# A change to a kernel

A Trainium2 kernel in raw Bass. Each change is traced through the code before it is run; then its result is given, and at the end why.

## The inputs

From the reference program:

~~~python
D_MODEL = 1024
BATCH = 1
SEQ = 2048
DEPTH = 1
DEC_BATCH = 8
DEC_SEQ = 8
PAST_LEN = 4096
PAGE_SIZE = 128
N_MIXERS = 4
W_GRP = D_MODEL // N_MIXERS
D_IN = 9 * W_GRP
LRU_HEADS = 4
LRU_HD = W_GRP // LRU_HEADS
LRU_CONV = 4
LRU_C = 8.0
SCONV_W = 3
S5_CH = 16
S5_GROUPS = W_GRP // S5_CH
S5_STATE = 64
ATT_HEADS = 4
HEAD_DIM = W_GRP // ATT_HEADS
PATTERNS = ((128, 1), (512, 4), (2048, 16))
MAX_WINDOW = 2048
Q_BLK = 128
REL_BUCKETS = 32
REL_MAX_DIST = 2048
N_GROUPS = 4
EXP_PER_GROUP = 8
N_EXPERTS = N_GROUPS * EXP_PER_GROUP
TOP_K = 2
D_EXPERT = 512
MOE_BLK = 128
EPS = 1e-6
NEG = -1e30
kernel_name = 'hybrid_parallel_groups_decode_step'
~~~

The reference program's inputs, by name, type and shape:

~~~text
x_prompt: float32 [1, 2048, 1024]
x_sample: float32 [8, 8, 1024]
c_prompt: float32 [1, 1024]
c_sample: float32 [8, 1024]
state_lru_h: float32 [1, 8, 256]
state_lru_conv: float32 [1, 8, 3, 256]
state_sconv: float32 [1, 8, 2, 256]
state_s5_re: float32 [1, 8, 16, 64]
state_s5_im: float32 [1, 8, 16, 64]
cache_win_k: float32 [1, 8, 2048, 4, 64]
cache_win_v: float32 [1, 8, 2048, 4, 64]
rel_bias: float32 [32, 4]
mod_w: float32 [1, 1024, 6144]
mod_b: float32 [1, 6144]
norm_mix: float32 [1, 1024]
norm_ffn: float32 [1, 1024]
w_in: float32 [1, 1024, 2304]
lru_conv_w: float32 [1, 4, 256]
lru_conv_b: float32 [1, 256]
lru_wa: float32 [1, 4, 64, 64]
lru_ba: float32 [1, 256]
lru_wx: float32 [1, 4, 64, 64]
lru_bx: float32 [1, 256]
lru_lambda: float32 [1, 256]
sconv_w: float32 [1, 3, 256]
s5_log_dt: float32 [1, 16]
s5_a_re: float32 [1, 16, 64]
s5_a_im: float32 [1, 16, 64]
s5_b_re: float32 [1, 16, 64, 16]
s5_b_im: float32 [1, 16, 64, 16]
s5_c_re: float32 [1, 16, 16, 64]
s5_c_im: float32 [1, 16, 16, 64]
s5_d: float32 [1, 256]
s5_glu_w: float32 [1, 256, 512]
s5_glu_b: float32 [1, 512]
q_norm: float32 [1, 64]
k_norm: float32 [1, 64]
out_norm: float32 [1, 1024]
w_out: float32 [1, 1024, 1024]
router_g_w: float32 [1, 1024, 4]
router_g_b: float32 [1, 4]
router_e_w: float32 [1, 1024, 32]
router_e_b: float32 [1, 32]
moe_w_gate: float32 [1, 32, 1024, 512]
moe_w_up: float32 [1, 32, 1024, 512]
moe_w_down: float32 [1, 32, 512, 1024]
~~~

## The kernel

This version passes the check below. Parts that the changes do not touch are left out, as marked.

~~~python
from contextlib import ExitStack
import numpy as np
import concourse.bass as bass
from concourse import mybir
F32 = mybir.dt.float32
I32 = mybir.dt.int32
ALU = mybir.AluOpType
ACT = mybir.ActivationFunctionType
AX = mybir.AxisListType
P = 128
D = 1024
KT = D // P
TP = 2048
NB, NS = 8, 8
T = TP + NB * NS
# ... lines 16 to 23 left out
GH = 8
# ... lines 25 to 39 left out
GRP, EPG, NE = 4, 8, 32
MOEB = 256
NBLK = (2 * T + NE * (MOEB - 1)) // MOEB
NSUB = 2 * NBLK
NSLOT = NBLK * MOEB
LAST = NBLK // 2 - 1
assert NBLK % 2 == 0
# ... lines 47 to 54 left out
SECOND = ["att_exp", "att_max", "att_o", "att_pT", "att_ptA", "att_ptV", "att_pv", "att_s", "comb_done", "dest_ready", "g_mm",
          "h2T_mm", "h2T_ready", "h2_ready", "h2_stored", "hT_mm", "hT_ready", "h_ready2", "lg_free", "lg_mm", "mrg_d",
          "mrg_e", "mrg_o", "mrg_sqrt", "mrg_ss", "odT_mm", "odT_ready", "prj_free", "prj_mm", "qb_ready",
          "route_const", "route_done", "rt_e", "rt_mm", "rt_oh", "rt_x", "silu", "smp_exp", "smp_max", "smp_o", "smp_pT",
          "smp_pt", "smp_pv", "smp_s", "tok_copied", "u_mm", "x1_ready", "x1_sqrt", "x1_ss", "x1_var", "xT_mm", "xtA", "xtV",
          "yA", "yV", "y_mm", "tab_mm", "tab_done",
# ... lines 61 to 69 left out
def build(nc, A, O):
    with ExitStack() as ctx:
        sems = {}
        def S(name):
            name = AGAIN.get(name, name)
            if name not in sems:
                sems[name] = ctx.enter_context(nc.semaphore(name))
            return sems[name]
        def linker(eng, name):
            count = [0]
            def link(ins):
                count[0] += 1
                ins.then_inc(S(name), 1)
                eng.wait_ge(S(name), count[0])
# ... lines 84 to 86 left out
        def take(n, at=None):
            if at is None:
# ... lines 89 to 92 left out
        bank = [ctx.enter_context(nc.psum_tensor(f"bank{i}", [P, 512], F32)) for i in range(8)]
# ... lines 94 to 100 left out
        def V(name, i=None):
            a, w = VCOLS[name]
            return vec[:, a:a + w] if i is None else vec[:, a + i:a + i + 1]
# ... lines 104 to 181 left out
        wg = take(2 * 4096).rearrange("p (s k n) -> p s k n", s=2, k=KT)
        wu = take(2 * 4096).rearrange("p (s k n) -> p s k n", s=2, k=KT)
        wd = take(2 * 4096).rearrange("p (s k n) -> p s k n", s=2, k=4)
        xg = take(2 * 1024).rearrange("p (s d) -> p s d", s=2)
        xgT = take(2 * 1024).rearrange("p (s k t) -> p s k t", s=2, k=KT)
        gs = take(512)
# ... lines 188 to 193 left out
        toks = take(NSUB).bitcast(I32)
        tokc = take(2).bitcast(I32)
        bexp = take(NBLK).bitcast(I32)
        used = take(NSUB).bitcast(I32)
        zero_i = take(NSUB).bitcast(I32)
# ... lines 199 to 203 left out
        blk0 = take(NSUB)
        zsum = take(NSUB)
        assert top[0] <= 53200, top[0]
        io_i = rs.rearrange("p n i e -> p (n i e)")[:, 0:32].bitcast(I32)
        blk_i = rs.rearrange("p n i e -> p (n i e)")[:, 32:32 + NSUB].bitcast(I32)
        cmpb = take(NSUB * 32, s5_at).rearrange("p (b e) -> p b e", b=NSUB)
        cmpc = take(NSUB * 32, s5_at + NSUB * 32).rearrange("p (b e) -> p b e", b=NSUB)
# ... lines 211 to 220 left out
        def dram(name, shape, dt=F32):
            return nc.dram_tensor(name, shape, dt).ap()
# ... lines 223 to 237 left out
        SCHEDULE = [("mod",), ("s5par",), ("norm1",), ("z", 0), ("z", 1), ("z", 2), ("z", 3), ("z", 4),
                    ("A", 0), ("z", 5), ("A", 1), ("z", 6), ("outA",), ("z", 7), ("s5prep", 0), ("z", 8), ("s5", 0), ("z", 9),
# ... lines 240 to 246 left out
        TILES = {"A": 10, "s5prep": 4, "s5": 16 + 4 + 1 + 8, "outA": 5, "outB": 5, "outC": 5, "glu": 20, "qkv": 1}
# ... lines 248 to 254 left out
        MIX = [s for s in SCHEDULE if s[0] in ("A", "B", "s5prep", "s5", "outA", "outB", "outC", "glu")]
        ORD = {s: i for i, s in enumerate(MIX)}
        OUTN = {s[0]: i + 1 for i, s in enumerate(s for s in MIX if s[0].startswith("out"))}
        ST_MIX, _n = {}, 0
        for s in MIX:
            _n += {"A": 64, "B": 32, "s5": 32}.get(s[0], 0)
            ST_MIX[s] = _n
        def run(steps):
            for step in SCHEDULE:
                f = steps.get(step[0])
                if f:
                    f(step, *step[1:])
        def barrier(eng):
            def f(step, n):
                eng.sem_inc(S("phase"), 1)
                eng.wait_ge(S("phase"), 5 * n)
                if n == 1:
                    if eng is nc.sync:
                        for name in FIRST[:len(SECOND)]:
                            eng.sem_clear(S(name))
                        eng.drain().then_inc(S("cleared"), 1)
                    eng.wait_ge(S("cleared"), 1)
                    eng.sem_inc(S("second_part"), 1)
# ... lines 278 to 283 stand in the diff
            BLOCKS.append((0, n, slice(n * QB, (n + 1) * QB), slice(k0 * QB, (n + 1) * QB), range(k0, n + 1)))
        for r in range(4):
            for n in range(4):
                BLOCKS.append((1, 4 * r + n, slice(r + 4 * QB * n, r + 4 * (QB * (n + 1) - 1) + 1, 4),
                               slice(r, r + 4 * (QB * (n + 1) - 1) + 1, 4), range(4 * r, 4 * r + n + 1)))
        NU = 4 * len(BLOCKS)
        block = ctx.enter_context(nc.Block())
        @block.sync
        def _(sp):
            def mod(step):
                sp.dma_start(vec, A["vec"]).then_inc(S("ld_vec"), 16)
                sp.dma_start(ident, A["ident"]).then_inc(S("ld_vec"), 16)
                sp.dma_start(jmat, A["jmat"]).then_inc(S("ld_vec"), 16)
                sp.dma_start(cT, A["cT"]).then_inc(S("ld_vec"), 16)
                sp.dma_start(modb[0:1, :], A["mod_b"]).then_inc(S("ld_vec"), 16)
                sp.dma_start(gatew, A["gatew"]).then_inc(S("ld_gatew"), 16)
                sp.dma_start(s5p[:, 0:3, :], A["s5p"]).then_inc(S("ld_s5"), 16)
                sp.dma_start(s5b, A["s5b"]).then_inc(S("ld_s5"), 16)
                for n in range(12):
                    if n >= 4:
                        sp.wait_ge(S("mod_mm"), n - 3)
                    sp.dma_start(modw[:, n % 4], A["mod_w"][n]).then_inc(S(f"ld_modw{n % 4}"), 16)
            def norm1(step):
                sp.wait_ge(S("mod_mm"), 12)
                for c, (t0, w) in enumerate(CHUNKS):
                    sp.dma_start(hT[:, :, t0:t0 + w], A["xT"][:, :, t0:t0 + w]).then_inc(S(f"ld_x{c}"), 16)
            def z(step, i):
                if i >= 3:
                    sp.wait_ge(S("z_mm"), 5 * (i - 2))
                sp.dma_start(wz[:, i % 3], A["w_z"][i]).then_inc(S(f"ld_wz{i % 3}"), 16)
                if i == 0:
                    sp.wait_ge(S("zero_ready"), 1)
                m = NSUB // 12
                dst = ye_d[i * m * P:(i + 1) * m * P].rearrange("(p n) (h d) -> p (n h) d", p=P, h=2)
                sp.dma_start(dst, zero.unsqueeze(1).broadcast_to([P, 2 * m, 512])).then_inc(S("st_zero_ye"), 16)
            def qkv(step, i):
                if i == 0:
# ... lines 321 to 323 left out
                    sp.dma_start(wqkv, A["w_qkv"]).then_inc(S("ld_qkvw"), 16)
                    sp.dma_start(gain, A["qk_gain"]).then_inc(S("ld_qkvw"), 16)
# ... lines 326 to 338 left out
            def tab(step):
                sp.dma_start(tabc[0:33], A["tabc"]).then_inc(S("ld_tab"), 16)
                sp.dma_start(rbx[0:33], A["rbx"]).then_inc(S("ld_tab"), 16)
# ... lines 342 to 350 left out
                for h in range(4):
                    sp.dma_start(t1[:, h, :], bass.AP(tensor=sk1_d.tensor, offset=h * P * L1 + 127, ap=[[L1 - 1, P], [1, 256]])).then_inc(S("ld_t1"), 16)
                    sp.dma_start(t2[:, h, :], bass.AP(tensor=sk2_d.tensor, offset=h * P * L2 + 127, ap=[[L2 - 1, P], [1, 512]])).then_inc(S("ld_t1"), 16)
                for b in range(4):
                    for h in range(4):
                        p0 = 32 * b + 8 * h
                        sp.dma_start(ts[p0:p0 + 8, :], bass.AP(tensor=sk3_d.tensor, offset=h * 8 * L3 + 7,
# ... lines 358 to 364 left out
                sp.dma_start(hsel, A["hsel"]).then_inc(S("ld_vn"), 16)
# ... lines 366 to 372 left out
            def smp(step):
                for hf in range(2):
                    for b in range(4 * hf, 4 * hf + 4):
                        if b >= 2:
                            sp.wait_ge(S("smp_s"), b - 1)
                        sp.dma_start(kc[:, b % 2], A["kc"][b]).then_inc(S(f"ld_kc{b % 2}"), 16)
                    for b in range(4 * hf, 4 * hf + 4):
                        if b >= 2:
                            sp.wait_ge(S("smp_pv"), b - 1)
                        sp.dma_start(vc[:, b % 2], A["vc"][b]).then_inc(S(f"ld_vc{b % 2}"), 16)
# ... lines 383 to 387 left out
            def rows_(step):
                sp.dma_start(wo, A["w_out"]).then_inc(S("ld_wo"), 16)
                sp.dma_start(rw, A["rw"]).then_inc(S("ld_wo"), 16)
                sp.dma_start(rb[0:1], A["rb"]).then_inc(S("ld_wo"), 16)
                sp.dma_start(nrow, A["nffn"].broadcast_to([P, D])).then_inc(S("ld_rows"), 16)
# ... lines 393 to 397 left out
            def mrg(step, i):
                r, t0 = rows(i), i * P
                if i >= 3:
                    sp.wait_ge(S("prj_mm"), 2 * (i - 2))
                sp.dma_start(mixl[:, i % 3, :, 0:r], mix_d[:, :, t0:t0 + r].rearrange("k p t -> p k t")).then_inc(S(f"ld_mix{i % 3}"), 16)
                if i >= 2:
                    sp.wait_ge(S("mrg_o"), i - 1)
                if i < NT - 1:
                    sp.dma_start(ma[:, i % 2].rearrange("p q h c -> p q (h c)"),
                                 att_d[:, t0:t0 + P].rearrange("q t c -> t q c")).then_inc(S(f"ld_ma{i % 2}"), 16)
                else:
                    for b in range(NB):
                        sp.dma_start(od[8 * b:8 * b + 8, i % 2].rearrange("p (h c) -> p h c", h=4),
                                     smp_d[b].rearrange("h s c -> s h c")).then_inc(S("ld_od"), 16)
                if i >= 2:
                    sp.wait_ge(S("x1_ready"), i - 1)
                sp.dma_start(xt[0:r, i % 2], A["x"][t0:t0 + r]).then_inc(S(f"ld_xt{i % 2}"), 16)
            def nrm(step, i):
                r, t0 = rows(i), i * P
                sp.wait_ge(S("h2_ready"), i + 1)
                sp.dma_start(x1_d[t0:t0 + r], x1[0:r, i % 2]).then_inc(S(f"st_x1{i % 2}"), 16)
                sp.dma_start(h2_d[t0:t0 + r], h2[0:r, i % 2]).then_inc(S(f"st_h2{i % 2}"), 16)
            def route(step):
                for q in range(2):
                    sp.wait_ge(S(f"st_x1{q}"), 16 * (9 - q))
                    sp.wait_ge(S(f"st_h2{q}"), 16 * (9 - q))
# ... lines 424 to 450 stand in the diff
                    if q == 0:
                        sp.dma_start(g2r[:, 0], mod_d[0:1, 5 * D:6 * D].broadcast_to([P, D])).then_inc(S("ld_g2"), 16)
                        for b in range(NB):
                            sp.dma_start(g2r[8 * b:8 * b + 8, 1], mod_d[1 + b:2 + b, 5 * D:6 * D].broadcast_to([8, D])).then_inc(S("ld_g2"), 16)
                    if q >= 4:
                        sp.wait_ge(S(f"st_out{q % 4}"), 16 * (q // 4))
                    sp.dma_start(cx[0:r, q % 4], x1_d[t0:t0 + r]).then_inc(S(f"ld_cx{q % 4}"), 16)
                    if q >= 2:
                        store(q - 2)
                store(NT - 2)
                store(NT - 1)
                for q in range(4):
                    sp.wait_ge(S(f"st_out{q}"), 16 * len(range(q, NT, 4)))
            def store(q):
                r, t0 = rows(q), q * P
                sp.wait_ge(S("comb_done"), q + 1)
                sp.dma_start(O["y"][t0:t0 + r], cx[0:r, q % 4]).then_inc(S(f"st_out{q % 4}"), 16)
            run({"mod": mod, "norm1": norm1, "z": z, "qkv": qkv, "bar": bar, "tab": tab, "att": att, "smp": smp, "rows": rows_,
                 "mrg": mrg, "nrm": nrm, "route": route, "moe": moe, "comb": comb})
        @block.gpsimd
        def _(pool):
            link = linker(pool, "pool_own")
            link(pool.memset(zero, 0.0))
# ... lines 474 to 515 left out
            def s5(step, j):
# ... lines 517 to 522 left out
                pool.dma_start(hb[:, :, NCP:NC], A["s5_0"][:, GH * j:GH * j + GH]).then_inc(S("ld_u"), 16)
# ... lines 524 to 531 left out
            def glu(step):
                begin(step)
                pool.dma_start(buf[6][:, 0:1024], A["glu_w"]).then_inc(S("ld_glu"), 16)
# ... lines 535 to 542 left out
                    pool.dma_start(mix_d[row + j], buf[3 + j][:, 0:T]).then_inc(S("st_mixd"), 16)
            def bar(step, n):
                if n == 1:
                    pool.wait_ge(S("st_mix"), 16 * 16)
                    pool.wait_ge(S("st_mixd"), 16 * 6)
                barrier(pool)(step, n)
            def route(step):
                link(pool.memset(zero_i, 0))
                link(pool.iota(tids, pattern=[[P, NT]], base=0, channel_multiplier=1))
                link(pool.iota(io_i, pattern=[[1, 32]], base=-64, channel_multiplier=0))
                link(pool.iota(blk_i, pattern=[[P, NSUB]], base=0, channel_multiplier=0))
                link(pool.memset(tri, 1.0))
                link(pool.affine_select(out=tri, in_=tri, compare_op=ALU.is_gt, fill=0.0, base=0, pattern=[[1, P]], channel_multiplier=-1))
                pool.dma_start(tok_d.rearrange("(p b) o -> p (b o)", p=P), zero_i).then_inc(S("st_zero"), 16)
                pool.sem_inc(S("route_const"), 1)
                pool.wait_ge(S("st_zero"), 16)
                pool.wait_ge(S("dest_ready"), 1)
                for i in range(NT):
                    r = rows(i)
                    for k in range(2):
                        pool.indirect_dma_start(out=tok_d, out_offset=bass.IndirectOffsetOnAxis(ap=dest[0:r, i, k:k + 1], axis=0),
                                                in_=tids[0:r, i:i + 1], in_offset=None).then_inc(S("st_tok"), 16)
                pool.wait_ge(S("st_tok"), 16 * 2 * NT)
# ... lines 566 to 587 stand in the diff
                    if q >= 4:
                        pool.wait_ge(S("comb_done"), q - 3)
                    for k in range(2):
                        pool.indirect_dma_start(out=cy[0:r, q % 4, k], out_offset=None, in_=ye_d,
                                                in_offset=bass.IndirectOffsetOnAxis(ap=dest[0:r, q, k:k + 1], axis=0)).then_inc(S(f"ld_cy{q % 4}"), 16)
            run({"A": lru, "B": sconv, "s5prep": s5prep, "s5": s5, "glu": glu, "outA": out, "outB": out, "outC": out,
                 "bar": bar, "route": route, "moe": moe, "comb": comb})
        @block.scalar
        def _(act):
            link = linker(act, "act_own")
            def mod(step):
                act.wait_ge(S("ld_vec"), 16 * 5)
                link(act.activation(cS, cT, ACT.Silu))
                act.sem_inc(S("c_silu"), 1)
            def mod_rows():
                for n in range(12):
                    act.wait_ge(S("mod_mm"), n + 1)
                    link(act.copy(modrow[0:9, n * 512:(n + 1) * 512], bank[n % 2][0:9, :]))
                    act.sem_inc(S("mod_row"), 1)
                act.dma_start(mod_d, modrow[0:9, :]).then_inc(S("mod_stored"), 16)
            def s5par(step):
                act.wait_ge(S("ld_s5"), 32)
                link(act.activation(s5p[:, 3], s5p[:, 2], ACT.Exp))
# ... lines 611 to 639 left out
            def z(step, i):
# ... lines 641 to 643 left out
                for c, (t0, w) in enumerate(CHUNKS):
                    n = 5 * i + c
                    act.wait_ge(S("z_mm"), n + 1)
                    if sl == UC:
                        o = zst[:, i % 2].rearrange("p (s n) -> p n s", s=CL)[:, t0 // CL:(t0 + w) // CL, :]
                        link(act.copy(o, bank[n % 2][:, 0:w].rearrange("p (n s) -> p n s", s=CL)))
                    else:
                        link(act.copy(zst[:, i % 2, t0:t0 + w], bank[n % 2][:, 0:w]))
# ... lines 652 to 667 left out
            def s5(step, j):
                b0 = base[step] + 21
                for g in range(GH):
                    act.wait_ge(S("mx_full"), b0 + g + 1)
                    link(act.copy(buf[7][:, g * NC:(g + 1) * NC], mx(b0 + g)[:, 0:NC]))
# ... lines 673 to 695 left out
            def qkv(step, i):
                if i < NT:
# ... lines 698 to 701 left out
                    link(act.copy(vst[0:r, i % 2], bank[7][0:r, 0:256]))
# ... lines 703 to 711 left out
                if i:
# ... lines 713 to 717 left out
                    link(act.copy(tst[:, :, 0:r], mx(n).rearrange("p (n t) -> p n t", n=4)[:, :, 0:r]))
                    act.sem_inc(S(f"mx_free{n % RB}"), 1)
                    act.sem_inc(S("qkT_ready"), 1)
            def bar(step, n):
# ... lines 722 to 724 left out
                if n == 4:
                    for q in range(2):
                        act.wait_ge(S(f"st_ye{q}"), 16 * NSUB // 2)
                barrier(act)(step, n)
            def tab(step):
                for c in range(7):
                    w = min(512, L1 + L2 + L3 - 512 * c)
                    act.wait_ge(S("tab_mm"), c + 1)
                    link(act.copy(tabs[0:4, 512 * c:512 * c + w], bank[c][0:4, 0:w]))
                act.sem_inc(S("tab_done"), 1)
            def att(step):
# ... lines 736 to 743 left out
                def evac(u):
                    if u % 2:
# ... lines 746 to 749 left out
                        link(act.copy(pt[:, u % 4, 0:w], bank[2 + u % 2][:, 0:w]))
# ... lines 751 to 756 left out
            def smp(step):
                for hf in range(2):
# ... lines 759 to 761 left out
                    for q in range(3):
                        act.wait_ge(S("smp_pT"), 3 * hf + q + 1)
                        w = 4 if q < 2 else 2
                        link(act.copy(spt[:, 4 * q:4 * q + w], bank[3 + q][:, 0:P * w].rearrange("p (n m) -> p n m", m=P)))
                        if q == 2:
                            link(act.copy(spt[0:8, 10], bank[5][0:8, 2 * P:3 * P]))
# ... lines 768 to 776 left out
                act.sem_inc(S("mrg_sqrt"), 1)
                act.wait_ge(S("odT_mm"), i + 1)
                if i >= 2:
                    act.wait_ge(S("prj_mm"), 2 * (i - 1))
                for k in range(2):
                    link(act.activation(odt[:, i % 2, k, 0:r], bank[4][:, k * P:k * P + r], ACT.Copy, scale=V("out_norm", 6 + k)))
                act.sem_inc(S("odT_ready"), 1)
            def nrm(step, i):
                r = rows(i)
                act.wait_ge(S("x1_ready"), i + 1)
                link(act.activation(xsq[0:r], x1[0:r, i % 2], ACT.Square, accum_out=mw[0:r, 10, 0:1]))
                act.sem_inc(S("x1_ss"), 1)
                act.wait_ge(S("x1_var"), i + 1)
                link(act.activation(mw[0:r, 10, 0:1], mw[0:r, 10, 0:1], ACT.Sqrt))
                act.sem_inc(S("x1_sqrt"), 1)
                for q in range(2):
                    act.wait_ge(S("h2T_mm"), 2 * i + q + 1)
                    link(act.copy(h2T[:, i % 2, 4 * q:4 * q + 4, 0:r],
                                  bank[2 + q][:, :].rearrange("p (k t) -> p k t", k=4)[:, :, 0:r]))
                act.sem_inc(S("h2T_ready"), 1)
            def route(step):
                act.wait_ge(S("rt_x"), 1)
                link(act.activation(rs[:, 0, :, 0:4], rs[:, 0, :, 0:4], ACT.Exp))
# ... lines 800 to 849 stand in the diff
        @block.vector
        def _(dve):
            link = linker(dve, "dve_own")
            TT, STT, TS = dve.tensor_tensor, dve.scalar_tensor_tensor, dve.tensor_scalar
            def bc(ap, w):
                return ap.unsqueeze(2).broadcast_to([ap.shape[0], ap.shape[1], w])
            def s5par(step):
                ar, ai, ldt, stp, ex, ang, mag, co, si, abr, abi, zr, zi, m8, t1, t2 = (s5p[:, n] for n in range(16))
                BX, BY, CX, CY = (s5b[:, n] for n in range(4))
                dve.wait_ge(S("ld_vec"), 16 * 5)
                dve.wait_ge(S("ld_s5"), 32)
                dve.wait_ge(S("s5_step"), 1)
                link(TT(ex, ar, stp, ALU.mult))
                link(TT(ang, ai, stp, ALU.mult))
                def reduce_angle(dst, shift):
                    link(TS(dst, ang, shift, None, ALU.add))
                    link(TS(mag, dst, float(0.5 / np.pi), 12582912.0, ALU.mult, ALU.add))
                    link(TS(mag, mag, 12582912.0, None, ALU.subtract))
                    link(STT(dst, mag, -6.28125, dst, ALU.mult, ALU.add))
                    link(STT(dst, mag, float(-(2 * np.pi - 6.28125)), dst, ALU.mult, ALU.add))
                    link(TS(dst, dst, 3.1415925, -3.1415925, ALU.min, ALU.max))
                reduce_angle(t1, 0.0)
# ... lines 872 to 1012 left out
            def s5prep(step, j):
                X, Y, CX, CY = (s5b[:, n, GH * j:GH * j + GH] for n in range(4))
                gs = slice(GH * j, GH * j + GH)
                t1 = buf[2][:, 0:128].rearrange("p (g c) -> p g c", g=GH)
                t2 = buf[2][:, 128:256].rearrange("p (g c) -> p g c", g=GH)
                for d in range(CL + 1):
                    link(TT(t1, CX, bc(pwr[:, d, gs], SC), ALU.mult))
                    link(TT(t2, CY, bc(pwi[:, d, gs], SC), ALU.mult))
# ... lines 1021 to 1023 left out
                for s in range(CL):
                    link(TT(t1, X, bc(pwr[:, CL - 1 - s, gs], SC), ALU.mult))
                    link(TT(t2, Y, bc(pwi[:, CL - 1 - s, gs], SC), ALU.mult))
# ... lines 1027 to 1043 left out
            def s5(step, j):
                gs = slice(GH * j, GH * j + GH)
# ... lines 1046 to 1049 left out
                for lv in range(8):
                    L = 1 << lv
                    cr, ci = bc(rot[:, 0, lv, gs], L), bc(rot[:, 1, lv, gs], L)
# ... lines 1053 to 1084 left out
                link(TT(hfin_p[:, gs], gi[:, :, NCP - 1], tmp[:, :, NCP - 1], ALU.add))
                n = b0 + 20
                dve.wait_ge(S("mx_full"), n + 1)
                hs = hfin_s[:, gs]
                sj = hfin[:, 208:272].rearrange("p (g b) -> p g b", g=GH)
                link(TT(sj, mx(n)[:, 0:64].rearrange("p (g b) -> p g b", g=GH), bc(pwi[:, CL, gs], NB), ALU.mult))
                dve.sem_inc(S(f"mx_free{n % RB}"), 1)
                link(TT(hs, hb[:, :, NCP:NC], bc(pwr[:, CL, gs], NB), ALU.mult))
# ... lines 1093 to 1287 left out
            def route(step):
# ... lines 1289 to 1298 left out
                def first_max(dst, src, mx_, iota, tmp, w):
                    link(dve.tensor_reduce(mx_, src, AX.X, ALU.max))
                    link(TT(tmp, src, bc(mx_, w), ALU.is_equal))
# ... lines 1302 to 1338 left out
                    link(dve.tensor_reduce(rs[:, 2, :, 2], t, AX.X, ALU.add))
                    link(dve.tensor_copy(dest[:, :, k], rs[:, 2, :, 2]))
                dve.sem_inc(S("dest_ready"), 1)
                def over(ap):
                    return ap[0:1].unsqueeze(1).broadcast_to([1, NSUB, 32])
                link(TT(cmpb[0:1], over(ends), bc(blk0[0:1], 32), ALU.is_le))
                link(dve.tensor_reduce(zsum[0:1], cmpb[0:1], AX.X, ALU.add))
                link(TS(zsum[0:1], zsum[0:1], float(NE - 1), None, ALU.min))
                link(dve.tensor_copy(bexp[0:1], zsum[0:1].rearrange("p (b two) -> p b two", two=2)[:, :, 0]))
                link(TT(cnt, cnt, bs, ALU.add))
                link(TT(cmpb[0:1], over(bs), bc(blk0[0:1], 32), ALU.is_le))
                link(TT(cmpc[0:1], over(cnt), bc(blk0[0:1], 32), ALU.is_gt))
                link(TT(cmpb[0:1], cmpb[0:1], cmpc[0:1], ALU.mult))
                link(dve.tensor_reduce(zsum[0:1], cmpb[0:1], AX.X, ALU.add))
                link(dve.tensor_copy(used[0:1], zsum[0:1]))
                dve.sem_inc(S("route_done"), 1)
                dve.wait_ge(S("rt_e"), 1)
                gp, ex, p1 = rs[:, 2, :, 0], rs[:, 1, :, 0], rs[:, 1, :, 1]
                link(dve.tensor_reduce(gp, gx, AX.X, ALU.add))
                link(dve.reciprocal(gp, gp))
                link(TS(p1, ex, 1.0, None, ALU.add))
                link(dve.reciprocal(p1, p1))
                link(TT(gate[:, :, 0], p1, gp, ALU.mult))
# ... lines 1362 to 1411 stand in the diff
                    r = rows(q)
                    g = g2r[0:r, int(q == NT - 1)]
                    dve.wait_ge(S(f"ld_cy{q % 4}"), 32 * (q // 4 + 1))
                    dve.wait_ge(S(f"ld_cx{q % 4}"), 16 * (q // 4 + 1))
                    y1, y2 = cy[0:r, q % 4, 0], cy[0:r, q % 4, 1]
                    link(TS(y1, y1, gate[0:r, q, 0:1], None, ALU.mult))
                    link(STT(y1, y2, gate[0:r, q, 1:2], y1, ALU.mult, ALU.add))
                    link(TT(y1, y1, g, ALU.mult))
                    link(TT(cx[0:r, q % 4], cx[0:r, q % 4], y1, ALU.add))
                    dve.sem_inc(S("comb_done"), 1)
            run({"s5par": s5par, "norm1": norm1, "A": lru, "B": sconv, "s5prep": s5prep, "s5": s5, "glu": glu,
                 "outA": out, "outB": out, "outC": out, "qkv": qkv, "bar": barrier(dve), "att": att, "smp": smp,
                 "rows": rows_, "mrg": mrg, "prj": prj, "nrm": nrm, "route": route, "moe": moe, "comb": comb})
        @block.tensor
        def _(pe):
            mm = pe.matmul
            def mod(step):
                pe.wait_ge(S("ones_ready"), 1)
                pe.wait_ge(S("c_silu"), 1)
                for n in range(12):
                    pe.wait_ge(S(f"ld_modw{n % 4}"), 16 * (n // 4 + 1))
                    if n >= 2:
                        pe.wait_ge(S("mod_row"), n - 1)
# ... lines 1435 to 1563 left out
            def att(step):
# ... lines 1565 to 1574 left out
                def turn(u):
                    vt = BLOCKS[u // 4][4]
                    pe.wait_ge(S("att_exp"), u + 1)
                    if u >= 2:
                        pe.wait_ge(S("att_ptA" if u % 2 else "att_ptV"), u // 2)
                    for c in range(len(vt)):
                        ins = pe.transpose(bank[2 + u % 2][:, c * P:(c + 1) * P], pp[:, u % 4, c * P:(c + 1) * P], ident)
                    ins.then_inc(S("att_pT"), 1)
# ... lines 1583 to 1593 left out
                for u in range(NU + 3):
                    if u < NU:
                        scores(u)
                    if 0 <= u - 1 < NU:
                        turn(u - 1)
# ... lines 1599 to 1661 left out
            def nrm(step, i):
                r = rows(i)
                pe.wait_ge(S("h2_ready"), i + 1)
                if i:
                    pe.wait_ge(S("h2T_ready"), i)
                for q in range(2):
                    for k in range(4):
                        kk = 4 * q + k
                        ins = pe.transpose(bank[2 + q][:, k * P:k * P + r], h2[0:r, i % 2, kk * P:(kk + 1) * P], ident[0:r, 0:r])
                    ins.then_inc(S("h2T_mm"), 1)
                pe.wait_ge(S("h2T_ready"), i + 1)
                if i:
                    pe.wait_ge(S("lg_free"), i)
                for k in range(KT):
                    mm(bank[5][0:r, 0:36], h2T[:, i % 2, k, 0:r], rw[:, k, :], start=(k == 0), stop=False)
                mm(bank[5][0:r, 0:36], ones[0:1, 0:r], rb[0:1, :], start=False, stop=True).then_inc(S("lg_mm"), 1)
            def route(step):
                pe.wait_ge(S("rt_oh"), 1)
                pe.wait_ge(S("route_const"), 1)
                mf = rt[2].rearrange("p i e -> p (i e)")
                mm(bank[0][:, :], tri, mf[:, 0:512], start=True, stop=True)
                mm(bank[1][:, 0:32], tri, mf[:, 512:544], start=True, stop=True)
                mm(bank[2][:, :], ones, mf[:, 0:512], start=True, stop=True)
# ... lines 1685 to 1763 stand in the diff
def _bucket(n):
    n = np.asarray(n).astype(np.int32)
    nf = np.maximum(n, 1).astype(np.float32)
    large = 16 + (np.log(nf / 16) / np.log(2048 / 16) * 16).astype(np.int32)
    return np.where(n < 16, n, np.minimum(large, BK - 1)).astype(np.int32)
def _table_constants():
    near = lambda d: (d >= 0) & (d <= 128)
    mid = lambda d: (d >= 0) & (d % 4 == 0) & (d <= 512)
    far = lambda d: (d >= 0) & (d % 16 == 0) & (d <= 2048)
    d1 = 255 - np.arange(L1)
    d2 = 4 * (511 - np.arange(L2))
    d3 = 2055 - np.arange(L3)
    out = []
    for d, n in ((d1, near(d1) * 1), (d2, mid(d2) * 1 + far(d2)), (d3, near(d3) * 1 + mid(d3) + far(d3))):
        oh = (np.arange(BK)[:, None] == _bucket(np.clip(d, 0, None))[None]) * (n > 0)
        add = np.where(n > 0, np.log(np.maximum(n, 1)), NEG)
        out.append(np.concatenate([oh, add[None]], axis=0))
    return np.concatenate(out, axis=1).astype(np.float32)
_OUT_SHAPES = {
    "y": (T, D), "k": (T, 256), "v": (T, 256),
    "p_lru_h": (256, 1), "s_lru_h": (256, 8), "p_lru_conv": (256, 3), "s_lru_conv": (256, 8, 3),
    "p_sconv": (256, 2), "s_sconv": (256, 8, 2), "p_s5": (P, 16), "s_s5": (P, 16, 8),
}
def _columns(v):
    return np.asarray(v).reshape(-1, P).T
def layout(i):
# ... lines 1790 to 1841 left out
    f["wg"] = i["moe_w_gate"][0].reshape(NE, P, KT * DE)
    f["wu"] = i["moe_w_up"][0].reshape(NE, P, KT * DE)
    f["wd"] = i["moe_w_down"][0].reshape(NE, P, 4 * D)
    return {n: np.ascontiguousarray(v) for n, v in f.items()}
def kernel(**inputs):
# ... lines 1847 to 1850 left out
    A = {n: nc.dram_tensor(n, a.shape, mybir.dt.from_np(a.dtype), kind="ExternalInput").ap() for n, a in arrays.items()}
    O = {n: nc.dram_tensor("o_" + n, s, F32, kind="ExternalOutput").ap() for n, s in _OUT_SHAPES.items()}
    build(nc, A, O)
# ... lines 1854 to 1866 left out
~~~

## The check

Each version is built for the chip and then run in the instruction-level simulator with its race detector on. The run must end, and the outputs must be finite and agree with the reference within bounds. A version can fail by a data race, a semaphore race, a deadlock, NaN or inf, wrong values, a read of memory that it has not written, or a refusal by the build. The simulator fills memory that was never written with NaN and refuses most reads of bytes that still belong to an earlier tile. The race detector takes semaphore waits and drains, with what follows from them, as order. Queue order serves between TensorE's matmuls and transposes, except in the row-tile case below; on another engine it does not order a compute instruction's write after an earlier compute instruction's read, whatever the distance. It also counts as data races, when nothing orders them, two engines on one PSUM bank and 32-partition quadrant, reads included; two matmuls from different row tiles of one tiling mode into one bank and quadrant; and two Pool instructions in which different Q7 cores both read or both write the same 16 partitions, the cores being counted from each operand's start partition. A wait on an engine's compute instruction covers its earlier compute instructions. Most reads of SBUF or PSUM bytes last written under another tensor's name are refused, padding included.

## Change 1, to the kernel above

~~~diff
--- before.py
+++ after.py
@@ -278,6 +278,30 @@
             return f
         def rows(i):
             return min(P, T - i * P)
+        def flag(eng, b):
+            return eng.value_load(used[0:1, bass.ds(b, 1)], min_val=0, max_val=1)
+        def if_used(eng, u, work, signals):
+            if u is None:
+                work()
+                return
+            with eng.If(u > 0):
+                work()
+            with eng.Else():
+                for name, before, n in signals:
+                    if not (isinstance(before, int) and before == 0):
+                        eng.wait_ge(S(name), before)
+                    eng.sem_inc(S(name), n)
+        def quads(eng, sub, signals):
+            for q in range(4):
+                sub(0, q, None if q == 0 or eng is nc.gpsimd else flag(eng, q))
+            with eng.Fori(1, LAST) as it:
+                four(eng, it, sub, signals)
+            four(eng, LAST, sub, signals)
+        def four(eng, it, sub, signals):
+            def work():
+                for q in range(4):
+                    sub(it, q, None if q == 0 or eng is nc.gpsimd else flag(eng, it * 4 + q))
+            if_used(eng, flag(eng, it * 4), work, signals(it))
         BLOCKS = []
         for n in range(TP // QB):
             k0 = max(n - 1, 0)
@@ -424,27 +448,20 @@
                 sp.sem_inc(S("h2_stored"), 1)
             def moe(step):
                 sp.wait_ge(S("route_done"), 1)
-                def blk(it, s, first):
-                    b = it * 2 + s
-                    e = sp.value_load(bexp[0:1, bass.ds(b, 1)], min_val=0, max_val=NE - 1)
-                    u = sp.value_load(used[0:1, bass.ds(b * 2, 1)], min_val=0, max_val=1)
-                    parts = (("g_mm", wg, A["wg"]), ("u_mm", wu, A["wu"]), ("y_mm", wd, A["wd"]))
-                    with sp.If(u > 0):
+                parts = (("g_mm", wg, A["wg"]), ("u_mm", wu, A["wu"]), ("y_mm", wd, A["wd"]))
+                def sub(it, q, u):
+                    if q % 2:
+                        return
+                    b, s = it * 4 + q, q // 2
+                    e = sp.value_load(bexp[0:1, bass.ds(it * 2 + s, 1)], min_val=0, max_val=NE - 1)
+                    def work():
                         for name, w, src in parts:
-                            if not first:
-                                sp.wait_ge(S(name), b * 2 - 2)
+                            if not isinstance(it, int) or it > 0:
+                                sp.wait_ge(S(name), b - 2)
                             sp.dma_start(w[:, s].rearrange("p k n -> p (k n)"),
                                          src[bass.ds(e, 1)].rearrange("o p n -> (o p) n")).then_inc(S(f"ld_{name}{s}"), 16)
-                    with sp.Else():
-                        for name, w, src in parts:
-                            if not first:
-                                sp.wait_ge(S(name), b * 2 - 2)
-                            sp.sem_inc(S(f"ld_{name}{s}"), 16)
-                blk(0, 0, True)
-                blk(0, 1, True)
-                with sp.Fori(1, NBLK // 2) as it:
-                    blk(it, 0, False)
-                    blk(it, 1, False)
+                    if_used(sp, u, work, [(f"ld_{name}{s}", it * 16, 16) for name, w, src in parts])
+                quads(sp, sub, lambda it: [(f"ld_{name}{s}", it * 16, 16) for name, w, src in parts for s in range(2)])
             def comb(step):
                 for q in range(NT):
                     r, t0 = rows(q), q * P
@@ -566,22 +583,23 @@
                 pool.dma_start(toks, tok_d.rearrange("(b p) o -> p (b o)", p=P), allow_slow_non_contiguous=True).then_inc(S("ld_toks"), 16)
                 pool.wait_ge(S("ld_toks"), 16)
                 pool.wait_ge(S("h2_stored"), 1)
+                pool.wait_ge(S("route_done"), 1)
             def moe(step):
-                def sub(it, s, first):
-                    b = it * 2 + s
-                    if not first:
+                def sub(it, q, u):
+                    b, s = it * 4 + q, q % 2
+                    if not (isinstance(b, int) and b < 2):
                         pool.wait_ge(S("xT_mm"), 2 * b - 2)
                         pool.sem_inc(S("xg_turn"), 1)
+                        pool.wait_ge(S(f"ld_xg{s}"), it * 32 + 16 * (q // 2))
                     pool.tensor_copy(tokc[:, s:s + 1], toks[:, bass.ds(b, 1)]).then_inc(S("tok_copied"), 1)
                     pool.wait_ge(S("tok_copied"), b + 1)
                     pool.sem_inc(S("xg_turn"), 1)
                     pool.indirect_dma_start(out=xg[:, s], out_offset=None, in_=h2_d,
                                             in_offset=bass.IndirectOffsetOnAxis(ap=tokc[:, s:s + 1], axis=0)).then_inc(S(f"ld_xg{s}"), 16)
-                sub(0, 0, True)
-                sub(0, 1, True)
-                with pool.Fori(1, NSUB // 2) as it:
-                    sub(it, 0, False)
-                    sub(it, 1, False)
+                    if q == 3:
+                        for n in range(2):
+                            pool.wait_ge(S(f"ld_xg{n}"), it * 32 + 32)
+                quads(pool, sub, lambda it: [("tok_copied", it * 4, 4)])
             def comb(step):
                 for q in range(NT):
                     r = rows(q)
@@ -800,50 +818,42 @@
                 link(act.activation(rs[:, 1, :, 0], rs[:, 1, :, 0], ACT.Exp))
                 act.sem_inc(S("rt_e"), 1)
             def moe(step):
+                act.wait_ge(S("route_done"), 1)
                 def xt_half(b, s, u):
-                    with act.If(u > 0):
+                    def work():
                         act.wait_ge(S("xT_mm"), b * 2 + 2)
                         act.copy(xgT[:, s, 4:8], bank[1][:, :].rearrange("p (k t) -> p k t", k=4)).then_inc(S("xtA"), 1)
-                    with act.Else():
-                        act.wait_ge(S("xT_mm"), b * 2 + 2)
-                        act.sem_inc(S("xtA"), 1)
-                def sub(it, q, last=False):
+                    if_used(act, u, work, [("xtA", b, 1)])
+                def silu(b, u):
+                    def work():
+                        act.wait_ge(S("g_mm"), b + 1)
+                        if not (isinstance(b, int) and b == 0):
+                            act.wait_ge(S("h_ready2"), b)
+                        act.activation(gs, bank[2][:, :], ACT.Silu).then_inc(S("silu"), 1)
+                    if_used(act, u, work, [("silu", b, 1)])
+                def sub(it, q, u):
                     b, s = it * 4 + q, q % 2
                     first = isinstance(b, int) and b < 2
-                    u = act.value_load(used[0:1, bass.ds(b, 1)], min_val=0, max_val=1)
-                    with act.If(u > 0):
-                        act.wait_ge(S("g_mm"), b + 1)
-                        act.activation(gs, bank[2][:, :], ACT.Silu).then_inc(S("silu"), 1)
-                    with act.Else():
-                        act.wait_ge(S("g_mm"), b + 1)
-                        act.sem_inc(S("silu"), 1)
-                    if not last:
-                        un = act.value_load(used[0:1, bass.ds(b + 1, 1)], min_val=0, max_val=1)
-                        xt_half(b + 1, 1 - s, un)
-                    with act.If(u > 0):
+                    stored = it * 32 + 16 * (q // 2)
+                    last = isinstance(it, int) and it == LAST
+                    if not (last and q == 3):
+                        silu(b + 1, flag(act, b + 1))
+                    if not (last and q >= 2):
+                        xt_half(b + 2, s, flag(act, b + 2))
+                    def work():
                         act.wait_ge(S("y_mm"), b + 1)
                         if not first:
-                            act.wait_ge(S(f"st_ye{s}"), it * 32 + 16 * (q // 2))
+                            act.wait_ge(S(f"st_ye{s}"), stored)
                         act.copy(yb[:, s, 512:1024], bank[5][:, :]).then_inc(S("yA"), 1)
                         act.wait_ge(S("yA"), b + 1)
                         act.wait_ge(S("yV"), b + 1)
                         act.dma_start(ye_d[bass.ds(b * P, P)], yb[:, s]).then_inc(S(f"st_ye{s}"), 16)
-                    with act.Else():
-                        act.wait_ge(S("y_mm"), b + 1)
-                        if not first:
-                            act.wait_ge(S(f"st_ye{s}"), it * 32 + 16 * (q // 2))
-                        act.sem_inc(S("yA"), 1)
-                        act.wait_ge(S("yV"), b + 1)
-                        act.sem_inc(S(f"st_ye{s}"), 16)
-                act.wait_ge(S("xT_mm"), 2)
-                act.copy(xgT[:, 0, 4:8], bank[1][:, :].rearrange("p (k t) -> p k t", k=4)).then_inc(S("xtA"), 1)
-                for q in range(4):
-                    sub(0, q)
-                with act.Fori(1, LAST) as it:
-                    for q in range(4):
-                        sub(it, q)
-                for q in range(4):
-                    sub(LAST, q, last=q == 3)
+                    if_used(act, u, work, [("yA", b, 1), (f"st_ye{s}", stored, 16)])
+                xt_half(0, 0, None)
+                silu(0, None)
+                xt_half(1, 1, flag(act, 1))
+                quads(act, sub, lambda it: [("silu", it * 4 + 1, 4), ("xtA", it * 4 + 2, 4), ("yA", it * 4, 4),
+                                            ("st_ye0", it * 32, 32), ("st_ye1", it * 32, 32)])
             run({"mod": mod, "s5par": s5par, "norm1": norm1, "z": z, "A": lru, "s5": s5, "glu": glu,
                  "outA": out, "outB": out, "outC": out, "qkv": qkv, "bar": bar, "tab": tab, "att": att, "smp": smp,
                  "mrg": mrg, "nrm": nrm, "route": route, "moe": moe})
@@ -1362,50 +1372,32 @@
                 link(TT(gate[:, :, 1], gate[:, :, 0], ex, ALU.mult))
             def moe(step):
                 def xt_half(b, s, u):
-                    with dve.If(u > 0):
+                    def work():
                         dve.wait_ge(S("xT_mm"), b * 2 + 1)
                         dve.tensor_copy(xgT[:, s, 0:4], bank[0][:, :].rearrange("p (k t) -> p k t", k=4)).then_inc(S("xtV"), 1)
-                    with dve.Else():
-                        dve.wait_ge(S("xT_mm"), b * 2 + 1)
-                        dve.sem_inc(S("xtV"), 1)
-                def sub(it, q, last=False):
+                    if_used(dve, u, work, [("xtV", b, 1)])
+                def sub(it, q, u):
                     b, s = it * 4 + q, q % 2
                     first = isinstance(b, int) and b < 2
-                    u = dve.value_load(used[0:1, bass.ds(b, 1)], min_val=0, max_val=1)
-                    with dve.If(u > 0):
+                    last = isinstance(it, int) and it == LAST
+                    def hidden():
                         dve.wait_ge(S("silu"), b + 1)
                         dve.wait_ge(S("u_mm"), b + 1)
                         TT(hh, gs, bank[3][:, :], ALU.mult).then_inc(S("h_ready2"), 1)
-                    with dve.Else():
-                        dve.wait_ge(S("silu"), b + 1)
-                        dve.wait_ge(S("u_mm"), b + 1)
-                        dve.sem_inc(S("h_ready2"), 1)
-                    if not last:
-                        un = dve.value_load(used[0:1, bass.ds(b + 1, 1)], min_val=0, max_val=1)
-                        xt_half(b + 1, 1 - s, un)
-                    with dve.If(u > 0):
                         dve.wait_ge(S("hT_mm"), b + 1)
                         dve.tensor_copy(hhT, bank[6][:, :].rearrange("p (k t) -> p k t", k=4)).then_inc(S("hT_ready"), 1)
+                    if_used(dve, u, hidden, [("h_ready2", b, 1), ("hT_ready", b, 1)])
+                    if not (last and q >= 2):
+                        xt_half(b + 2, s, flag(dve, b + 2))
+                    def work():
                         dve.wait_ge(S("y_mm"), b + 1)
                         if not first:
                             dve.wait_ge(S(f"st_ye{s}"), it * 32 + 16 * (q // 2))
                         dve.tensor_copy(yb[:, s, 0:512], bank[4][:, :]).then_inc(S("yV"), 1)
-                    with dve.Else():
-                        dve.wait_ge(S("hT_mm"), b + 1)
-                        dve.sem_inc(S("hT_ready"), 1)
-                        dve.wait_ge(S("y_mm"), b + 1)
-                        if not first:
-                            dve.wait_ge(S(f"st_ye{s}"), it * 32 + 16 * (q // 2))
-                        dve.sem_inc(S("yV"), 1)
-                dve.wait_ge(S("xT_mm"), 1)
-                dve.tensor_copy(xgT[:, 0, 0:4], bank[0][:, :].rearrange("p (k t) -> p k t", k=4)).then_inc(S("xtV"), 1)
-                for q in range(4):
-                    sub(0, q)
-                with dve.Fori(1, LAST) as it:
-                    for q in range(4):
-                        sub(it, q)
-                for q in range(4):
-                    sub(LAST, q, last=q == 3)
+                    if_used(dve, u, work, [("yV", b, 1)])
+                xt_half(0, 0, None)
+                xt_half(1, 1, flag(dve, 1))
+                quads(dve, sub, lambda it: [("h_ready2", it * 4, 4), ("hT_ready", it * 4, 4), ("xtV", it * 4 + 2, 4), ("yV", it * 4, 4)])
             def comb(step):
                 dve.wait_ge(S("ld_g2"), 16 * 9)
                 for q in range(NT):
@@ -1685,79 +1677,62 @@
                 mm(bank[3][:, 0:32], ones, mf[:, 512:544], start=True, stop=True).then_inc(S("rt_mm"), 1)
             def moe(step):
                 pe.wait_ge(S("route_done"), 1)
-                def both(u, waits, work, signals):
-                    with pe.If(u > 0):
-                        waits()
-                        work()
-                    with pe.Else():
-                        waits()
-                        for sem, n in signals:
-                            pe.sem_inc(S(sem), n)
                 def turn(it, q, u):
                     s = q % 2
                     x = xg[:, s].rearrange("p (q k) -> p k q", k=KT)
-                    def waits():
+                    def work():
                         pe.wait_ge(S(f"ld_xg{s}"), it * 32 + 16 * (q // 2) + 16)
-                    def work():
                         for h in range(2):
                             for k in range(4):
                                 ins = pe.transpose(bank[h][:, k * P:(k + 1) * P], x[:, 4 * h + k, :], ident)
                             ins.then_inc(S("xT_mm"), 1)
-                    both(u, waits, work, [("xT_mm", 2)])
+                    if_used(pe, u, work, [("xT_mm", (it * 4 + q) * 2, 2)])
                 def up(w, bk, sem, it, q, u):
                     b, s, ws = it * 4 + q, q % 2, q // 2
-                    def waits():
+                    def work():
                         pe.wait_ge(S("xtA"), b + 1)
                         pe.wait_ge(S("xtV"), b + 1)
                         pe.wait_ge(S(f"ld_{sem}{ws}"), it * 16 + 16)
-                    def work():
+                        if sem == "g_mm" and not (isinstance(b, int) and b == 0):
+                            pe.wait_ge(S("silu"), b)
                         for k in range(KT):
                             ins = mm(bank[bk][:, :], xgT[:, s, k, :], w[:, ws, k, :], start=(k == 0), stop=(k == KT - 1))
                         ins.then_inc(S(sem), 1)
-                    both(u, waits, work, [(sem, 1)])
-                def flag(b):
-                    return pe.value_load(used[0:1, bass.ds(b, 1)], min_val=0, max_val=1)
-                def sub(it, q, last=False):
+                    if_used(pe, u, work, [(sem, b, 1)])
+                def after(it, q, n):
+                    return (it, q + n) if q + n < 4 else (it + 1, q + n - 4)
+                def sub(it, q, u):
                     b, ws = it * 4 + q, q // 2
                     first = isinstance(b, int) and b == 0
-                    u = flag(b)
+                    last = isinstance(it, int) and it == LAST
                     up(wu, 3, "u_mm", it, q, u)
-                    nx = (it, q + 1) if q < 3 else (it + 1, 0)
-                    if not last:
-                        un = flag(b + 1)
-                        turn(*nx, un)
-                    def hwaits():
-                        pe.wait_ge(S("h_ready2"), b + 1)
+                    if not (last and q == 3):
+                        up(wg, 2, "g_mm", *after(it, q, 1), flag(pe, b + 1))
                     def hturn():
                         hq = hh.rearrange("p (q k) -> p k q", k=4)
+                        pe.wait_ge(S("h_ready2"), b + 1)
                         for k in range(4):
                             ins = pe.transpose(bank[6][:, k * P:(k + 1) * P], hq[:, k, :], ident)
                         ins.then_inc(S("hT_mm"), 1)
-                    both(u, hwaits, hturn, [("hT_mm", 1)])
-                    if not last:
-                        up(wg, 2, "g_mm", *nx, un)
-                    def dwaits():
+                    if_used(pe, u, hturn, [("hT_mm", b, 1)])
+                    if not (last and q >= 2):
+                        turn(*after(it, q, 2), flag(pe, b + 2))
+                    def down():
                         pe.wait_ge(S("hT_ready"), b + 1)
                         pe.wait_ge(S(f"ld_y_mm{ws}"), it * 16 + 16)
                         if not first:
                             pe.wait_ge(S("yA"), b)
                             pe.wait_ge(S("yV"), b)
-                    def down():
                         for h in range(2):
                             for k in range(4):
                                 ins = mm(bank[4 + h][:, :], hhT[:, k, :], wd[:, ws, k, 512 * h:512 * h + 512], start=(k == 0), stop=(k == 3))
                         ins.then_inc(S("y_mm"), 1)
-                    both(u, dwaits, down, [("y_mm", 1)])
-                u = flag(0)
-                turn(0, 0, u)
-                up(wg, 2, "g_mm", 0, 0, u)
-                for q in range(4):
-                    sub(0, q)
-                with pe.Fori(1, LAST) as it:
-                    for q in range(4):
-                        sub(it, q)
-                for q in range(4):
-                    sub(LAST, q, last=q == 3)
+                    if_used(pe, u, down, [("y_mm", b, 1)])
+                turn(0, 0, None)
+                up(wg, 2, "g_mm", 0, 0, None)
+                turn(0, 1, flag(pe, 1))
+                quads(pe, sub, lambda it: [("u_mm", it * 4, 4), ("g_mm", it * 4 + 1, 4), ("hT_mm", it * 4, 4),
+                                           ("xT_mm", it * 8 + 4, 8), ("y_mm", it * 4, 4)])
             run({"mod": mod, "norm1": norm1, "z": z, "A": lru, "s5prep": s5prep, "s5": s5, "glu": glu,
                  "outA": out, "outB": out, "outC": out, "qkv": qkv, "bar": barrier(pe), "tab": tab, "att": att, "smp": smp,
                  "mrg": mrg, "prj": prj, "nrm": nrm, "route": route, "moe": moe})
~~~

### Trace

1. Hunks in order.
- Helpers `flag`, `if_used`, `quads` and `four`: quad 0 is unrolled, `Fori(1, LAST)` follows, then LAST. A whole quad is skipped on `used[it*4]`.
- SP moe: weight loads into `wg/wu/wd` slot `q//2`; semaphores `ld_g_mm/u_mm/y_mm{s}`.
- Pool: a `route_done` wait; gathers into `xg[:, s]`, with new `ld_xg` waits.
- Act: `silu` moved one sub ahead, `xt_half` two ahead; `gs`, `xgT`, banks 1, 2, 5, `yb`, `st_ye`.
- DVE: `hidden` (banks 3, 6), `xt_half(b+2)` (bank 0), `yV` (bank 4).
- PE: order u(b), g(b+1), hturn(b), turn(b+2), down(b).

2. Constants. T = 2112, so NBLK = (4224 + 8160)//256 = 48, NSUB = 96 and LAST = 23. Quads 0 to 23 cover b = 0 to 95, and `NSUB % 4` is 0.

3. Does `used[4*it] == 0` imply that the whole quad is empty? `used` is 1 for starts in [bs, bs+cnt), with experts laid out in 256-slot blocks (the lines computing `bs` are partly left out, but `bexp` takes one expert per two subs). The first sub of every occupied block is then used, and unoccupied blocks trail. The possible patterns are 1,1 and 1,0 per block, then zeros to the end. Two zeros in a row occur only in that tail, apart from empty work there.

4. Counts across skipped quads. Before quad `it`, PE has issued u to 4it, g to 4it+1, hT to 4it, turns 0..4it+1 (xT_mm 8it+4) and y to 4it. The signals list says exactly these. Act: silu 4it+1, xtA 4it+2, yA 4it, each `st_ye` 32it. DVE: xtV 4it+2, the others 4it. These match the prologues `turn(0,0)`, `up(g,0)`, `turn(0,1)` and `xt_half(0)`, `silu(0)`, `xt_half(1)`. For it = 23 skipped, g_mm ends at 93+4 = 97 and xT_mm at 188+8 = 196, above the 96 and 192 of the worked case; only `>=` waits read them, and no printed later step uses them. `st_ye` ends at 24*32 = 768 = `16 * NSUB // 2`, which the n == 4 barrier wants.

5. Can an Else increment satisfy a wait for unfinished work? The Else runs `eng.wait_ge(S(name), before)` and then `sem_inc`; the wait is on the engine's own earlier completions. So silu = b+1 after an unused b still means that subs 0..b-1 are complete. Increments stay ordered, DMA counts included: `("st_ye", stored, 16)` and `(ld_..., it*16, 16)`.

6. Removed upstream waits let idle engines run ahead. Act in the tail raises silu, xtA, yA and st_ye at once, but only after its own previous operations have finished. Every consumer reads these counts as "everything before is done", which remains true.

7. Banks 0/1. `turn(b+2)` overwrites turn(b+1). Just before it on PE, `up(wg, b+1)` waits xtA and xtV >= b+2. With b+1 unused, turn(b+1) did not happen; the older turn(b) was closed by u(b), which waits xtA, xtV >= b+1. First trip: turn(1) follows g(0), which waited for 1. Pattern 1,0,1 is covered.

8. `xgT` slot s: `xt_half(b+2)` replaces sub b. Act waits xT_mm >= 2b+6 and DVE 2b+5. PE issued u(b) and g(b) earlier, and the Trainium skill's page on TensorE states that matmuls complete in program order, so those reads are over.

9. Bank 2 and `gs`. g(b) waits `silu >= b`; `silu(b)` waits `h_ready2 >= b`, so TT(b-1) has read `gs`. These are exactly the two waits that moving g ahead of hturn requires. Bank 3: u(b) follows hturn(b-1), which waited h_ready2 >= b; with b-1 unused, hturn(b-2) supplied the wait for the last reader.

10. `hh`, bank 6, `hhT`. TT(b) writes `hh` after DVE waited hT_mm >= b inside `hidden(b-1)`. hturn(b) writes bank 6 after down(b-1) waited hT_ready >= b. The `hhT` copy of b waits hT_mm >= b+1, after down(b-1) in PE order. An unused b-1 leaves b-2 as previous user, with the same waits.

11. Banks 4/5 and `yb`. down(b) waits yA and yV >= b. Both halves wait `st_ye{s} >= it*32 + 16*(q//2)`, e.g. b = 6 (it 1, q 2): 48, being the stores of 0, 2 and 4. The store waits yA and yV >= b+1.

12. Pool gathers even unused subs of a used quad, while PE skips their `ld_xg` wait. Could the next gather overlap an unread one? The new `pool.wait_ge(S(f"ld_xg{s}"), it * 32 + 16 * (q // 2))` precedes both the `tokc` overwrite and the gather; q == 3 drains both slots. b = 2: wait 16 on ld_xg0, one gather. b = 4: 32, two gathers. xT_mm >= 2b-2 protects the PE read of b-2. Skipped quads leave ld_xg low, but no used quad follows (step 3). Unused token entries are zero from `zero_i`, a valid row. `used` is read by Pool after the added `route_done`; Act has the same added wait, SP and PE keep theirs, and DVE is the writer, its copy linked.

13. Weights. At sub b' (q 0 or 2) SP waits g_mm, u_mm, y_mm >= b'-2, i.e. both subs b'-4 and b'-3 of that slot are over. For it = 1, q = 0: 2. At quad 0 no wait is needed. PE waits `it*16+16`; g of the next quad gets (it+1)*16+16 through `after`. No two loads share a semaphore in flight, since the earlier one was consumed by its always-used first sub. Odd q merely loads a flag and returns.

14. Does the reordered pipeline deadlock? At sub b, Act wants g_mm b+2, needing xt(b+1) and silu(b), both issued during b-1, plus h_ready2 b+1, needing silu(b) and u(b). DVE's hidden(b) needs hturn(b), which PE issues after g(b+1); g waits nothing of Act later than xt_half(b+1), issued during b-1. turn(b+2) needs the gather for b+2, which needs xT_mm 2b+2, turn(b), past. down(b) needs hT_ready b+1, then Act's and DVE's y copies follow. Weights for b' need y_mm b'-2, finished at sub b'-3, before g(b') at sub b'-1. No cycle appears. At LAST, the `q == 3` and `q >= 2` guards agree on PE, Act and DVE.

15. Build questions. Nested `If` inside `If` inside `Fori` and Pool `value_load` are new; operand types otherwise repeat existing ones. The Trainium skill does not say how many registers these blocks may hold; flags are loaded one at a time, so few are live.

16. Forecast: the riskiest new access is the unconditional gather into `xg` whose completion PE may skip, closed by the Pool `ld_xg` wait; next is bank 2 under early g, closed by `pe.wait_ge(S("silu"), b)`. No failing access or count was found, so a pass is expected; the residual risk is in builder limits and unseen buffer layout.

Verdict before the run: it passes the check (chance of passing: 83 in 100).

### Result

The version passed the check.

## Why change 1 passed

A near version deadlocked:

~~~text
DeadlockException: Deadlock detected!
simulate(): machine quiescent with 5 timeline(s) still parked — deadlock:
  Core 0: PL waits for an instruction of its own.
  The program has branches, so an instruction said to be still to come may never run.
  Core 0: PL is stuck at I-1436 (EventSemaphore): ld_xg0 (Sem227) is 544 and must be >= 576. PL I-1364 (DMACopy, kernel.py:598) adds 16 on each pass of its loop, and PL is stuck in that loop at I-1436; 3 more instructions would add to it.
[cut]
~~~

From that version to this one:

~~~diff
--- before.py
+++ after.py
@@ -291,6 +291,5 @@
                     if not (isinstance(before, int) and before == 0):
                         eng.wait_ge(S(name), before)
-                    if n:
-                        eng.sem_inc(S(name), n)
+                    eng.sem_inc(S(name), n)
         def quads(eng, sub, signals):
             for q in range(4):
@@ -598,8 +597,8 @@
                     pool.indirect_dma_start(out=xg[:, s], out_offset=None, in_=h2_d,
                                             in_offset=bass.IndirectOffsetOnAxis(ap=tokc[:, s:s + 1], axis=0)).then_inc(S(f"ld_xg{s}"), 16)
-                    if isinstance(it, int) and it == LAST and q == 3:
+                    if q == 3:
                         for n in range(2):
-                            pool.wait_ge(S(f"ld_xg{n}"), 32 * (LAST + 1))
-                quads(pool, sub, lambda it: [("tok_copied", it * 4, 4), ("ld_xg0", it * 32, 0), ("ld_xg1", it * 32, 0)])
+                            pool.wait_ge(S(f"ld_xg{n}"), it * 32 + 32)
+                quads(pool, sub, lambda it: [("tok_copied", it * 4, 4)])
             def comb(step):
                 for q in range(NT):
~~~

The riskiest place is Pool's count of gathers once quads are skipped. A skipped quad issues no gather, so `ld_xg0` and `ld_xg1` stay where the last used quad left them.

The rule, which comes from the code, is that a cumulative wait must not count increments from a branch that did not run. This version keeps it. The waits on `it * 32 + 16 * (q // 2)` and, at `q == 3`, on `it * 32 + 32` both stand in the used branch. The skipped branch names only `("tok_copied", it * 4, 4)`, which it raises itself. Step 3's claim that no used quad follows a skipped one does the rest.

The near version's signal list also held `("ld_xg0", it * 32, 0)`: a wait in the Else with nothing added. A value of 544 is 17 * 32, so quads 0 to 16 had gathered and quad 17 was skipped, its own Else wait of 544 being met. Quad 18 then asks for 576 = 18 * 32. The message names the semaphore and the two values; that the stuck wait is the Else one is likely, not stated. The near version's wait for `32 * (LAST + 1)` = 768 is no second such fault: it stood in the last quad's used branch, and by step 3 a used last quad means that all 24 quads gathered, 24 * 32 = 768.

On a chip. No chip run of this version is shown, and a pass in the simulator leaves that open.

The trace in hindsight. The forecast was right. Step 12 decided it: it found that "Skipped quads leave ld_xg low, but no used quad follows" and placed the waits before the gathers of used quads; `ld_xg` is the count on which the near version hung. Step 4's counts recount correctly: 93 + 4 = 97, 188 + 8 = 196, 24 * 32 = 768. 

Step 3 rests partly on left-out lines for `bs` and the ordering of blocks, as it says. Step 15 left the builder's limits on nested branches and registers open; the pass settles them for this build. The pass supports the layout of `used` only for the inputs that were run.

To carry over. When whole groups of loop work become skippable, recount every cumulative semaphore wait on both branches for two skipped groups in a row: a skipped branch may wait only for counts that the branches that run, skipped ones included, really add.
